# A change to a kernel

A Trainium2 kernel in Tile. Each change is traced through the code before it is run; then its result is given, and at the end why.

## The reference

~~~python
import math
import jax, jax.numpy as jnp
from jax import lax
import numpy as np
D_MODEL = 1024
BATCH = 1
SEQ = 512
DEPTH = 1
PLE_DIM = 256
CONV_CH = 512
CONV_WIDTH = 31
ATTN_HEADS = 4
ATTN_HD = 64
ATTN_VD = 2 * ATTN_HD
ATTN_QK = ATTN_HEADS * 2 * ATTN_HD
ATTN_W = ATTN_HEADS * ATTN_VD
POOL_CH = 512
POOL_WINDOWS = (2, 4, 8, 16)
POOL_GROUPS = 4
POOL_GC = POOL_CH // POOL_GROUPS
N_BRANCH = 3
D_FF = 4 * D_MODEL
REL_BUCKETS = 32
REL_MAX_DIST = 128
Q_BLOCK = 128
EPS = 1e-6
IN_SPLITS = (CONV_CH, CONV_CH, ATTN_QK, ATTN_QK, ATTN_W, POOL_CH, N_BRANCH * D_MODEL)
D_IN = CONV_CH * 2 + ATTN_QK * 2 + ATTN_W + POOL_CH + N_BRANCH * D_MODEL
kernel_name = "hybrid_gated_conv_diffattn_pool_block"
def rmsnorm(x, g):
    xf = x.astype(jnp.float32)
    y = xf * lax.rsqrt(jnp.mean(xf * xf, axis=-1, keepdims=True) + EPS) * g
    return y.astype(x.dtype)
def layernorm(x, g, b):
    xf = x.astype(jnp.float32)
    mu = jnp.mean(xf, axis=-1, keepdims=True)
    xc = xf - mu
    var = jnp.mean(xc * xc, axis=-1, keepdims=True)
    return (xc * lax.rsqrt(var + EPS) * g + b).astype(x.dtype)
def split_cols(t):
    out, off = [], 0
    for w in IN_SPLITS:
        out.append(t[..., off:off + w])
        off += w
    return out
def rel_bucket(dist):
    n = jnp.maximum(dist, 0)
    max_exact = REL_BUCKETS // 2
    nf = jnp.maximum(n, 1).astype(jnp.float32)
    large = max_exact + (jnp.log(nf / max_exact) / math.log(REL_MAX_DIST / max_exact)
                         * (REL_BUCKETS - max_exact)).astype(jnp.int32)
    large = jnp.minimum(large, REL_BUCKETS - 1)
    return jnp.where(n < max_exact, n, large)
def conv_module(a, b, w_dw, b_dw, ln_g, ln_b, w_pw):
    u = a * jax.nn.sigmoid(b)
    u = lax.conv_general_dilated(u, w_dw, window_strides=(1,),
                                 padding=[(CONV_WIDTH - 1, 0)],
                                 dimension_numbers=("NWC", "WIO", "NWC"),
                                 feature_group_count=CONV_CH) + b_dw
    u = jax.nn.silu(layernorm(u, ln_g, ln_b))
    return u @ w_pw
def diff_attention(q, k, v, rel_bias, lam_p, subln_g, lambda_init):
    B, S = q.shape[0], q.shape[1]
    lp = lam_p.astype(jnp.float32)
    lam = jnp.exp(jnp.sum(lp[0] * lp[1])) - jnp.exp(jnp.sum(lp[2] * lp[3])) + lambda_init
    q = q * (ATTN_HD ** -0.5)
    outs = []
    for start in range(0, S, Q_BLOCK):
        end = start + Q_BLOCK
        qb, kb, vb = q[:, start:end], k[:, :end], v[:, :end]
        logits = jnp.einsum("bqhmd,bkhmd->bhmqk", qb, kb).astype(jnp.float32)
        dist = jnp.arange(start, end)[:, None] - jnp.arange(end)[None, :]
        bias = rel_bias[rel_bucket(dist)].astype(jnp.float32)
        bias = jnp.transpose(bias, (2, 0, 1))[None, :, None]
        logits = jnp.where(dist >= 0, logits + bias, -1e30)
        probs = jax.nn.softmax(logits, axis=-1)
        attn = probs[:, :, 0] - lam * probs[:, :, 1]
        outs.append(jnp.einsum("bhqk,bkhe->bqhe", attn.astype(vb.dtype), vb))
    o = jnp.concatenate(outs, axis=1)
    o = rmsnorm(o, subln_g) * (1.0 - lambda_init)
    return o.reshape(B, S, ATTN_W)
def pool_mixer(u, w_group, scale, w_proj):
    B, S, _ = u.shape
    uf = u.astype(jnp.float32).reshape(B, S, POOL_GROUPS, POOL_GC)
    c = jnp.pad(jnp.cumsum(uf, axis=1), ((0, 0), (1, 0), (0, 0), (0, 0)))
    t = jnp.arange(S)
    groups = []
    for g, w in enumerate(POOL_WINDOWS):
        lo = jnp.maximum(t + 1 - w, 0)
        cnt = jnp.minimum(t + 1, w).astype(jnp.float32)[None, :, None]
        mean = (c[:, 1:, g] - c[:, lo, g]) / cnt
        groups.append(mean - uf[:, :, g])
    pooled = jnp.stack(groups, axis=2)
    y = jnp.einsum("bsgc,gcd->bsgd", pooled, w_group.astype(jnp.float32))
    y = (y.reshape(B, S, POOL_CH) * scale).astype(u.dtype)
    return y @ w_proj
def setup_inputs(seed: int = 0) -> dict:
    key = jax.random.key(seed)
    ks = jax.random.split(key, 32)
    f32 = jnp.float32
    def nrm(k, shape, fan_in):
        return jax.random.normal(k, shape, f32) * (fan_in ** -0.5)
    def gain(k, shape):
        return 1.0 + 0.05 * jax.random.normal(k, shape, f32)
    def small(k, shape):
        return 0.02 * jax.random.normal(k, shape, f32)
    L = DEPTH
    return {
        "x": jax.random.normal(ks[0], (BATCH, SEQ, D_MODEL), f32),
        "p": jax.random.normal(ks[1], (DEPTH, BATCH, SEQ, PLE_DIM), f32),
        "rel_bias": 0.5 * jax.random.normal(ks[2], (REL_BUCKETS, ATTN_HEADS), f32),
        "g_pre_mix": gain(ks[3], (L, D_MODEL)),
        "w_in": nrm(ks[4], (L, D_MODEL, D_IN), D_MODEL),
        "conv_dw_w": nrm(ks[5], (L, CONV_WIDTH, 1, CONV_CH), CONV_WIDTH),
        "conv_dw_b": small(ks[6], (L, CONV_CH)),
        "conv_ln_g": gain(ks[7], (L, CONV_CH)),
        "conv_ln_b": small(ks[8], (L, CONV_CH)),
        "w_conv_out": nrm(ks[9], (L, CONV_CH, D_MODEL), CONV_CH),
        "lam_p": 0.1 * jax.random.normal(ks[10], (L, 4, ATTN_HD), f32),
        "subln_g": gain(ks[11], (L, ATTN_VD)),
        "w_attn_out": nrm(ks[12], (L, ATTN_W, D_MODEL), ATTN_W),
        "pool_w": nrm(ks[13], (L, POOL_GROUPS, POOL_GC, POOL_GC), POOL_GC),
        "pool_scale": gain(ks[14], (L, POOL_CH)),
        "w_pool_out": nrm(ks[15], (L, POOL_CH, D_MODEL), POOL_CH),
        "w_out": nrm(ks[16], (L, D_MODEL, D_MODEL), D_MODEL),
        "g_post_mix": gain(ks[17], (L, D_MODEL)),
        "g_pre_mlp": gain(ks[18], (L, D_MODEL)),
        "w_mlp_in": nrm(ks[19], (L, D_MODEL, D_FF), D_MODEL),
        "w_mlp_out": nrm(ks[20], (L, D_FF, D_MODEL), D_FF),
        "g_post_mlp": gain(ks[21], (L, D_MODEL)),
        "w_ple_proj": nrm(ks[22], (L, PLE_DIM, D_MODEL), PLE_DIM),
        "w_ple_gate": nrm(ks[23], (L, D_MODEL, D_MODEL), D_MODEL),
    }
def reference(x, p, rel_bias, g_pre_mix, w_in, conv_dw_w, conv_dw_b, conv_ln_g, conv_ln_b,
              w_conv_out, lam_p, subln_g, w_attn_out, pool_w, pool_scale, w_pool_out,
              w_out, g_post_mix, g_pre_mlp, w_mlp_in, w_mlp_out, g_post_mlp,
              w_ple_proj, w_ple_gate):
    B, S, D = x.shape
    for i in range(DEPTH):
        lambda_init = 0.8 - 0.6 * math.exp(-0.3 * i)
        h = rmsnorm(x, g_pre_mix[i])
        ca, cb, q, k, v, pu, gl = split_cols(h @ w_in[i])
        y_conv = conv_module(ca, cb, conv_dw_w[i], conv_dw_b[i], conv_ln_g[i], conv_ln_b[i],
                             w_conv_out[i])
        o = diff_attention(q.reshape(B, S, ATTN_HEADS, 2, ATTN_HD),
                           k.reshape(B, S, ATTN_HEADS, 2, ATTN_HD),
                           v.reshape(B, S, ATTN_HEADS, ATTN_VD),
                           rel_bias, lam_p[i], subln_g[i], lambda_init)
        y_attn = o @ w_attn_out[i]
        y_pool = pool_mixer(pu, pool_w[i], pool_scale[i], w_pool_out[i])
        gates = jax.nn.sigmoid(gl).reshape(B, S, N_BRANCH, D)
        merged = gates[:, :, 0] * y_conv + gates[:, :, 1] * y_attn + gates[:, :, 2] * y_pool
        x = x + rmsnorm(merged @ w_out[i], g_post_mix[i])
        h = rmsnorm(x, g_pre_mlp[i])
        f = jnp.square(jax.nn.relu(h @ w_mlp_in[i])) @ w_mlp_out[i]
        x = x + rmsnorm(f, g_post_mlp[i])
        x = x + jax.nn.sigmoid(x @ w_ple_gate[i]) * (p[i] @ w_ple_proj[i])
    return x
_drawn_inputs = setup_inputs
def setup_inputs(seed=0):
    import zlib
    import numpy as np
    out = dict(_drawn_inputs(seed))
    spreads = {}
    factors = {'conv_dw_b': 3.995, 'conv_ln_g': 2.897, 'conv_ln_b': 8.0}
    for name, (base, spread) in spreads.items():
        noise = np.random.default_rng([zlib.crc32(name.encode()), seed]).standard_normal(out[name].shape)
        drawn = base * np.exp(spread * noise) if base else spread * noise
        out[name] = __import__('jax').numpy.asarray(drawn.astype(out[name].dtype))
    for name, factor in factors.items():
        out[name] = (out[name] * factor).astype(out[name].dtype)
    return out
~~~

## The kernel

This version passes the check below. Parts that the changes do not touch are left out, as marked.

~~~python
import math
from contextlib import ExitStack
import concourse.bass as bass
import concourse.tile as tile
from concourse import mybir
from concourse.masks import make_identity
from concourse._compat import with_exitstack
F32 = mybir.dt.float32
F32R = mybir.dt.float32r
AF = mybir.ActivationFunctionType
ALU = mybir.AluOpType
P = 128
S = 512
HALF = 256
D = 1024
KT = 8
DFF = 4096
NH = 4
CW = 31
WINDOWS = (2, 4, 8, 16)
# ... lines 21 to 27 stand in the diff
LN_G, LN_B, POOL_S = DW_B + 4, DW_B + 8, DW_B + 12
SUBLN = DW_B + 16
LAM = SUBLN + 1
CINV = LAM + 256
NPAR = CINV + 64
# ... lines 33 to 60 stand in the diff
    nc = tc.nc
    cp = ctx.enter_context(tc.tile_pool(name="cp", bufs=1))
    rawp = ctx.enter_context(tc.tile_pool(name="rawp", bufs=2))
# ... lines 64 to 73 stand in the diff
        uid[0] += 1
        return (pool or ap).tile([P, n], dt, tag=tag, name=f"{name}_{uid[0]}")
    def bank(tag="mm"):
        uid[0] += 1
        return ps.tile([P, S], F32, tag=tag, name=f"{tag}_{uid[0]}")
    def small(n, name):
        uid[0] += 1
        return sp.tile([P, n], F32, tag=f"{name}{n}", name=f"{name}_{uid[0]}", bufs=8)
    def mul_split(h, l, src, scale=1.0):
        nc.scalar.activation(out=h, in_=src, func=AF.Copy, scale=scale)
        nc.vector.scalar_tensor_tensor(out=l, in0=src, scalar=scale, in1=h.bitcast(F32),
                                       op0=ALU.mult, op1=ALU.subtract)
    def mm3(o, sh, sl, mh, ml, first, last):
        nc.tensor.matmul(out=o, lhsT=sh, rhs=mh, start=first, stop=False)
# ... lines 88 to 103 stand in the diff
    nc.sync.dma_start(out=oh_sb, in_=onehot)
    ident = cp.tile([P, P], F32, name="ident")
    make_identity(nc, ident)
    ones_col = cp.tile([P, 1], F32, name="ones_col")
    nc.vector.memset(ones_col, 1.0)
    mean_mat = cp.tile([P, P], F32, name="mean_mat")
    nc.vector.memset(mean_mat, 1.0 / S)
    neghalf = cp.tile([P, 4], F32, name="neghalf")
    nc.vector.memset(neghalf, -0.5)
    def pcol(c, n=1):
        return par_sb[:, c:c + n]
    def rstd_from(ssq, inv_n, n, name):
        c = small(n, name + "c")
        nc.vector.tensor_scalar(out=c, in0=ssq, scalar1=inv_n, scalar2=EPS, op0=ALU.mult, op1=ALU.add)
        r = small(n, name + "r")
        nc.gpsimd.tensor_tensor(out=r, in0=c, in1=neghalf[:, 0:n], op=ALU.pow)
        return r
    def rstd_pe(sq, lo, n, inv_n, rB, tag="at"):
        with tc.high_priority(offset=400):
            rstd_pe_(sq, lo, n, inv_n, rB, tag)
    def rstd_pe_(sq, lo, n, inv_n, rB, tag):
        b = bank(tag)
        for j in range(n):
            nc.tensor.matmul(out=b[:, j:j + 1], lhsT=sq[:, lo + j * P:lo + (j + 1) * P], rhs=ones_col,
                             start=True, stop=True)
        r = rstd_from(b[:, 0:n], inv_n, n, "pe")
        b2 = bank(tag)
        for j in range(n):
            nc.tensor.matmul(out=b2[:, j * P:(j + 1) * P], lhsT=r[:, j:j + 1].to_broadcast([P, P]),
                             rhs=ident, start=True, stop=True)
        nc.scalar.copy(out=rB[:, lo:lo + n * P], in_=b2[:, 0:n * P])
    scratch = {}
    def rstd_dma(sq, inv_n, name, tag="at"):
        with tc.high_priority(offset=400):
            return rstd_dma_(sq, inv_n, name, tag)
    def rstd_dma_(sq, inv_n, name, tag):
        b = bank(tag)
        nc.tensor.matmul(out=b[0:1, :], lhsT=ones_col, rhs=sq, start=True, stop=True)
        row = act_tile("row")[0:1, :]
        nc.scalar.copy(out=row, in_=b[0:1, :])
        d1 = dr.tile([1, S], F32, name=f"d1_{name}")
        d2 = dr.tile([P, 4], F32, name=f"d2_{name}")
        nc.gpsimd.dma_start(out=d1, in_=row)
        c4 = small(4, "c4")
        nc.gpsimd.dma_start(out=c4, in_=bass.AP(tensor=d1.tensor, offset=d1.offset, ap=[[4, P], [1, 4]]))
        r = rstd_from(c4, inv_n, 4, "dm")
        nc.gpsimd.dma_start(out=d2, in_=r)
        rB = act_tile("rB")
# ... lines 152 to 204 stand in the diff
        mul_split(h, l, x_t[kt], pcol(G_PRE_MIX + kt))
        xn.append((h, l))
    lam_t = cp.tile([P, 8], F32, name="lam_t")
    lam_s = cp.tile([P, 2, 64], F32, name="lam_s")
    for i in range(2):
        a0 = LAM + 128 * i
        nc.vector.tensor_tensor(out=lam_s[:, i, :], in0=pcol(a0, 64), in1=pcol(a0 + 64, 64), op=ALU.mult)
        nc.vector.reduce_sum(out=lam_t[:, i:i + 1], in_=lam_s[:, i, :], axis=mybir.AxisListType.X)
    nc.scalar.activation(out=lam_t[:, 2:4], in_=lam_t[:, 0:2], func=AF.Exp)
    nc.vector.tensor_tensor(out=lam_t[:, 4:5], in0=lam_t[:, 3:4], in1=lam_t[:, 2:3], op=ALU.subtract)
    nc.vector.tensor_scalar(out=lam_t[:, 5:6], in0=lam_t[:, 4:5], scalar1=-LAMBDA_INIT, scalar2=None, op0=ALU.add)
    neg_lam = lam_t[:, 5:6]
    sub_g = cp.tile([P, 1], F32, name="sub_g")
    nc.vector.tensor_scalar(out=sub_g, in0=pcol(SUBLN), scalar1=1.0 - LAMBDA_INIT, scalar2=None, op0=ALU.mult)
    rel_r = rawp.tile([NH, 640], F32, tag="raw", name="rel_r")
    nc.vector.memset(rel_r, NEG)
    b = bank("at")
    nc.tensor.matmul(out=b[0:NH, :], lhsT=rb_sb, rhs=oh_sb, start=True, stop=True)
    nc.scalar.copy(out=rel_r[:, 0:S], in_=b[0:NH, :])
    rel_d = dr.tile([NH, 640], F32, name="rel_d")
# ... lines 225 to 237 stand in the diff
        for b, sc in zip(bs, (ATT_SCALE, 1.0)):
            h, l = act_tile("qkh", F32R), act_tile("qkl", F32R)
            mul_split(h, l, b, sc)
            res.append((h, l))
        return res
    ATT_SCALE = 0.125
    v_hl = []
    o_hl = [None] * NH
    def load_bias(h):
        t = act_tile("bias")
        src = rep_d[h]
# ... lines 249 to 261 stand in the diff
            for ph in range(3):
                for m in range(2):
                    lhs = (qh, qh, ql)[ph][64 * m:64 * m + 64, qb * P:(qb + 1) * P]
# ... lines 265 to 283 stand in the diff
            nc.vector.tensor_tensor(out=c1, in0=rc[:, 1:2], in1=neg_lam, op=ALU.mult)
# ... lines 285 to 321 stand in the diff
    def evac_glu(bs):
        u = act_tile("u", n=S + CW - 1)
        nc.gpsimd.memset(u[:, 0:CW - 1], 0.0)
        sg = act_tile("sg")
        nc.scalar.activation(out=sg, in_=bs[1], func=AF.Sigmoid)
        nc.vector.tensor_tensor(out=u[:, CW - 1:], in0=bs[0], in1=sg, op=ALU.mult)
        return u
    def conv(ct, u):
        acc = act_tile("acc")
        w0 = DW_W + ct * CW
        nc.scalar.activation(out=acc, in_=u[:, 0:S], func=AF.Identity, scale=pcol(w0), bias=pcol(DW_B + ct))
        for k in range(1, CW):
            nc.vector.scalar_tensor_tensor(out=acc, in0=u[:, k:k + S], scalar=pcol(w0 + k), in1=acc,
                                           op0=ALU.mult, op1=ALU.add)
            yield 0.67
        c_acc[ct] = acc
    def conv_norm():
        def total(ts, name):
            t = act_tile(name)
            nc.vector.tensor_tensor(out=t, in0=ts[0], in1=ts[1], op=ALU.add)
            for z in ts[2:]:
                nc.vector.tensor_tensor(out=t, in0=t, in1=z, op=ALU.add)
            return t
        mu = bank("at")
        nc.tensor.matmul(out=mu, lhsT=mean_mat, rhs=total(c_acc, "csum"), start=True, stop=True)
        yield 1.8
        sqs = []
        for ct in range(4):
            nc.vector.tensor_tensor(out=c_acc[ct], in0=c_acc[ct], in1=mu, op=ALU.subtract)
            q = act_tile("csq")
            nc.scalar.activation(out=q, in_=c_acc[ct], func=AF.Square)
# ... lines 353 to 359 stand in the diff
            sg = act_tile("csg")
            nc.scalar.activation(out=sg, in_=a, func=AF.Sigmoid, scale=pcol(LN_G + ct), bias=pcol(LN_B + ct))
            nc.scalar.activation(out=a, in_=a, func=AF.Identity, scale=pcol(LN_G + ct), bias=pcol(LN_B + ct))
            nc.vector.tensor_tensor(out=a, in0=a, in1=sg, op=ALU.mult)
            hl = act_tile("ch", F32R), act_tile("cl", F32R)
            mul_split(*hl, a)
            c_hl[ct] = hl
            yield 1.9
    PADW = 16
    y_hl = [None] * 4
    pw_hl = []
    def evac_pool(bs):
        us = []
        for b in bs:
            u = act_tile("pu", n=PADW + S)
            nc.gpsimd.memset(u[:, 0:PADW], 0.0)
            nc.scalar.copy(out=u[:, PADW:], in_=b)
            us.append(u)
        return us
    def pool_group(g, u):
        w = WINDOWS[g]
        cur, step = u, 1
        while step < w:
            nxt = act_tile("win", n=PADW + S)
            lo = 2 * step - 1
            nc.vector.tensor_tensor(out=nxt[:, lo:], in0=cur[:, lo:], in1=cur[:, lo - step:PADW + S - step], op=ALU.add)
            cur, step = nxt, 2 * step
            yield 0.62
        d = act_tile("pd")
        nc.vector.scalar_tensor_tensor(out=d, in0=cur[:, PADW:], scalar=1.0 / w, in1=u[:, PADW:],
                                       op0=ALU.mult, op1=ALU.subtract)
        e = small(16, "pe")
        nc.vector.tensor_tensor(out=e[:, 0:w], in0=cur[:, PADW:PADW + w], in1=pcol(CINV + 16 * g, w), op=ALU.mult)
        nc.vector.tensor_tensor(out=d[:, 0:w], in0=e[:, 0:w], in1=u[:, PADW:PADW + w], op=ALU.subtract)
        h, l = act_tile("pdh", F32R), act_tile("pdl", F32R)
        mul_split(h, l, d)
        yield 1.6
        b = bank("at")
        wh, wl = pw_hl[0]
        mm3(b, wh[:, g * P:(g + 1) * P], wl[:, g * P:(g + 1) * P], h, l, True, True)
        hl = act_tile("yh", F32R), act_tile("yl", F32R)
# ... lines 401 to 448 stand in the diff
        return g
    ywt = [None]
    def y_mm(m, src):
        if m % 2 == 0:
            ywt[0] = next_chunk()
        wh, wl = ywt[0]
        b = bank()
        for kt in range(4):
            c0 = ((m % 2) * 4 + kt) * P
            mm3(b, wh[:, c0:c0 + P], wl[:, c0:c0 + P], *src[kt], kt == 0, kt == 3)
        return b
    def add_branch(m, g, b):
        with tc.high_priority(offset=300):
            if merged[m] is None:
                merged[m] = act_tile("merged")
                nc.vector.tensor_tensor(out=merged[m], in0=b, in1=g, op=ALU.mult)
            else:
# ... lines 466 to 494 stand in the diff
        hl = act_tile("mgh", F32R), act_tile("mgl", F32R)
        mul_split(*hl, merged[m])
        mg.append(hl)
    x_t = []
    for kt in range(KT):
        t = act_tile("x")
        nc.sync.dma_start(out=t, in_=xT[:, kt, :])
        x_t.append(t)
    HALVES = (slice(0, HALF), slice(HALF, S))
    def split_output(src, group, evac, done):
        cs = [next_chunk() for _ in range(4)]
        bs = [bank() for _ in range(4)]
        for kt in range(KT):
            for (wh, wl), b in zip(cs, bs):
                mm3(b, wh[:, kt * P:(kt + 1) * P], wl[:, kt * P:(kt + 1) * P], *src[kt], kt == 0, kt == KT - 1)
        for m in range(4):
            evac(m, bs[m], slice(0, S))
        cs = [next_chunk() for _ in range(4)]
        bs = [bank() for _ in range(4)]
        for hf in range(2):
            sl = HALVES[hf]
            for m in range(4):
                wh, wl = cs[m]
                for kt in range(KT):
                    mm3(bs[m][:, sl], wh[:, kt * P:(kt + 1) * P], wl[:, kt * P:(kt + 1) * P],
                        src[kt][0][:, sl], src[kt][1][:, sl], kt == 0, kt == KT - 1)
                evac(m + 4, bs[m], sl)
            done(hf)
    mix = [act_tile("mix") for _ in range(KT)]
    msum = act_tile("msum")
    def sum_squares(total, src, first, sl):
        if first:
            nc.scalar.activation(out=total[:, sl], in_=src, func=AF.Square)
        else:
            q = act_tile("sq")
            nc.scalar.activation(out=q[:, sl], in_=src, func=AF.Square)
            nc.vector.tensor_tensor(out=total[:, sl], in0=total[:, sl], in1=q[:, sl], op=ALU.add)
    def evac_mix(m, b, sl):
        sum_squares(msum, b[:, sl], m == 0, sl)
        nc.scalar.copy(out=mix[m][:, sl], in_=b[:, sl])
    xg = [(act_tile("xgh", F32R, "xn", xnp), act_tile("xgl", F32R, "xn", xnp)) for _ in range(KT)]
    mB = act_tile("mB")
    x1sum = act_tile("x1sum")
    def residual_half(hf, src, ssum, rB, gcol, xs):
        sl = HALVES[hf]
        rstd_pe(ssum, hf * HALF, 2, 1.0 / D, rB)
        for m in range(KT):
            nc.vector.scalar_tensor_tensor(out=src[m][:, sl], in0=src[m][:, sl], scalar=pcol(gcol + m),
                                           in1=rB[:, sl], op0=ALU.mult, op1=ALU.mult)
            nc.vector.tensor_tensor(out=xs[m][:, sl], in0=xs[m][:, sl], in1=src[m][:, sl], op=ALU.add)
            yield m, sl
    def mix_done(hf):
        for m, sl in residual_half(hf, mix, msum, mB, G_POST_MIX, x_t):
            mul_split(xg[m][0][:, sl], xg[m][1][:, sl], x_t[m][:, sl], pcol(G_PRE_MLP + m))
        for m in range(KT):
            sl = HALVES[hf]
            sum_squares(x1sum, x_t[m][:, sl], m == 0, sl)
    split_output(mg, None, evac_mix, mix_done)
    def side_by_side_halves(src):
        cs = [next_chunk() for _ in range(4)]
        bs = [bank() for _ in range(4)]
        for sl in HALVES:
            for kt in range(KT):
                for (wh, wl), b in zip(cs, bs):
                    mm3(b[:, sl], wh[:, kt * P:(kt + 1) * P], wl[:, kt * P:(kt + 1) * P],
                        src[kt][0][:, sl], src[kt][1][:, sl], kt == 0, kt == KT - 1)
        return bs
    def one_tile(src, tag="mm"):
        wh, wl = next_chunk()
        b = bank(tag)
        for kt in range(KT):
            mm3(b, wh[:, kt * P:(kt + 1) * P], wl[:, kt * P:(kt + 1) * P], *src[kt], kt == 0, kt == KT - 1)
        return b
    f = [act_tile("f") for _ in range(KT)]
# ... lines 569 to 571 left out
    def hidden(b):
        t = act_tile("t")
        nc.vector.scalar_tensor_tensor(out=t, in0=b, scalar=0.0, in1=rB2[0], op0=ALU.max, op1=ALU.mult)
        nc.scalar.activation(out=t, in_=t, func=AF.Square)
        hl = act_tile("sh", F32R), act_tile("sl", F32R)
        mul_split(*hl, t)
        return hl
    x2 = []
    def evac_f(m, b, sl):
        nc.vector.tensor_tensor(out=f[m][:, sl], in0=f[m][:, sl], in1=b[:, sl], op=ALU.add)
        sum_squares(fsum, f[m][:, sl], m == 0, sl)
    def f_done(hf):
        if not x2:
            x2.extend((act_tile("x2h", F32R, "xn", xnp), act_tile("x2l", F32R, "xn", xnp)) for _ in range(KT))
        for m, sl in residual_half(hf, f, fsum, fB, G_POST_MLP, x_t):
            mul_split(x2[m][0][:, sl], x2[m][1][:, sl], x_t[m][:, sl])
    for quarter in range(4):
        s_hl = []
        if quarter == 0:
            bs = side_by_side_halves(xg)
            rB2[0] = rstd_dma(x1sum, 1.0 / D, "x1")
            s_hl = [hidden(b) for b in bs]
            s_hl += [hidden(one_tile(xg, "at" if i < 2 else "mm")) for i in range(4)]
        else:
            s_hl = [hidden(one_tile(xg)) for _ in range(8)]
        if quarter < 3:
            for m in range(KT):
                b = one_tile(s_hl)
                if quarter == 0:
                    nc.scalar.copy(out=f[m], in_=b)
# ... lines 602 to 605 left out
    proj = []
    for m in range(KT):
        t = act_tile("proj2")
        nc.sync.dma_start(out=t, in_=proj_d[m])
        proj.append(t)
    def finish(m, b, sl):
        g = act_tile("pg")
        nc.scalar.activation(out=g[:, sl], in_=b[:, sl], func=AF.Sigmoid)
        nc.vector.tensor_tensor(out=g[:, sl], in0=g[:, sl], in1=proj[m][:, sl], op=ALU.mult)
        nc.vector.tensor_tensor(out=g[:, sl], in0=g[:, sl], in1=x_t[m][:, sl], op=ALU.add)
        nc.sync.dma_start(out=out[:, m, sl], in_=g[:, sl])
    for m, b in enumerate(side_by_side_halves(x2)):
        finish(m, b, slice(0, S))
    for m in range(4, KT):
        b = one_tile(x2, "at")
        finish(m, b, slice(0, S))
# ... lines 622 to 628 left out
def _layout(inp):
    import numpy as np
    g = {k: np.asarray(v) for k, v in inp.items()}
    f = np.float32
    def feat(a, n):
        return np.ascontiguousarray(a.T.reshape(n, P, S).transpose(1, 0, 2))
    def tiles(w):
        k, m = w.shape
        return w.reshape(k // P, P, m // P, P).transpose(2, 1, 0, 3)
    w_in = g["w_in"][0]
    cols = lambda a, n: w_in[:, a:a + n]
    m_tiles = lambda w: [t.reshape(P, -1) for t in tiles(w)]
    conv_a, conv_b = m_tiles(cols(0, 512)), m_tiles(cols(512, 512))
    q, k = m_tiles(cols(1024, 512)), m_tiles(cols(1536, 512))
    pool = m_tiles(cols(2560, 512))
    gates = m_tiles(cols(3072, 3072))
    v = cols(2048, 512).reshape(KT, P, 512).transpose(1, 0, 2)
    def pairs(w, n):
# ... lines 647 to 657 stand in the diff
    ch += [pw]
    for br, w in ((2, "w_pool_out"), (1, "w_attn_out")):
        y = pairs(g[w][0], 2)
        for i in range(4):
            ch += gates[br * 8 + 2 * i:br * 8 + 2 * i + 2] + [y[i]]
    ch += gates[0:8] + pairs(g["w_conv_out"][0], 2)
    ch += m_tiles(g["w_out"][0])
    w1 = m_tiles(g["w_mlp_in"][0])
    for i in range(4):
        ch += w1[8 * i:8 * i + 8] + m_tiles(g["w_mlp_out"][0][1024 * i:1024 * i + 1024])
    ch += m_tiles(g["w_ple_gate"][0])
    if len(ch) % 2:
        ch.append(np.zeros((P, 1024), f))
    wts = np.ascontiguousarray(np.stack(ch).reshape(-1, 2, P, 1024).transpose(0, 2, 1, 3).reshape(-1, P, 2048))
    par = np.zeros((P, NPAR), f)
    vec = lambda a: a.reshape(-1, P).T
# ... lines 674 to 677 left out
    par[:, DW_W:DW_W + 4 * CW] = dw.reshape(CW, 4, P).transpose(2, 1, 0).reshape(P, -1)
# ... lines 679 to 681 left out
    par[:, LAM:LAM + 256] = g["lam_p"][0].reshape(1, 256)
    for i, w in enumerate(WINDOWS):
        par[:, CINV + 16 * i:CINV + 16 * i + 16] = (f(1.0) / np.minimum(np.arange(16) + 1, w).astype(f))[None]
    onehot = np.zeros((32, S), f)
    onehot[_rel_bucket(S - 1 - np.arange(S)), np.arange(S)] = 1.0
    return [feat(g["x"][0], KT), feat(g["p"][0, 0], 2), wts, par, np.ascontiguousarray(g["rel_bias"]), onehot]
_INS = ["xT", "pT", "wts", "par", "rel_bias", "onehot"]
_OUTS = [((P, KT, S), "float32")]
def kernel(**inputs):
# ... lines 691 to 697 left out
    for name, a in zip(_INS, _layout(inputs)):
        arrays[f"in_{name}_dram"] = a
        args.append(nc.dram_tensor(f"in_{name}_dram", a.shape, _mybir.dt.from_np(a.dtype), kind="ExternalInput").ap())
    for i, (shape, dtype) in enumerate(_OUTS):
        dt = _mybir.dt.from_np(_np.dtype(dtype))
        args.append(nc.dram_tensor(f"out_{i}_dram", shape, dt, kind="ExternalOutput").ap())
# ... lines 704 to 707 left out
    return _np.ascontiguousarray(got.transpose(2, 1, 0).reshape(1, S, D))
~~~

## The check

Each version is built for the chip and then run in the instruction-level simulator with its race detector on. The run must end, and the outputs must be finite and agree with the reference within bounds. A version can fail by a data race, a semaphore race, a deadlock, NaN or inf, wrong values, a read of memory that it has not written, or a refusal by the build. The simulator fills memory that was never written with NaN and refuses most reads of bytes that still belong to an earlier tile. Tile gives a tile its slot at its first write; tiles of one tag take their slots in the order in which the code first writes them, while other ready work may be reordered; a deadlock over slots is found when the kernel is built.

## Change 1, to the kernel above

~~~diff
--- before.py
+++ after.py
@@ -21,7 +21,6 @@
 EPS = 1e-6
 NEG = -1e30
 LAMBDA_INIT = 0.8 - 0.6 * math.exp(-0.3 * 0)
-AHEAD = 4
 G_PRE_MIX, G_POST_MIX, G_PRE_MLP, G_POST_MLP = 0, 8, 16, 24
 DW_W = 32
 DW_B = DW_W + 4 * CW
@@ -33,28 +32,39 @@
 class Weights:
     def __init__(self, tc, wdram, raw_pool, hl_pool):
         self.tc, self.nc, self.w = tc, tc.nc, wdram
-        self.raw_pool, self.hl_pool = raw_pool, hl_pool
+        self.raw_pool = raw_pool
+        self.turns = [hl_pool] * 5
         self.n = wdram.shape[0] * 2
-        self.done = 0
-        self.tiles = {}
-        self.raw = None
+        self.loaded = self.done = 0
+        self.tiles, self.raw = {}, {}
+    def load(self, i):
+        while self.loaded <= min(i, self.n - 1):
+            c = self.loaded
+            if c % 2 == 0:
+                self.raw[c // 2] = self.raw_pool.tile([P, 2048], F32, tag="raw", name=f"raw{c}")
+            t = self.raw[c // 2]
+            if c < 2:
+                cols = slice(c * 1024, c * 1024 + 1024)
+                self.nc.sync.dma_start(out=t[:, cols], in_=self.w[0][:, cols])
+            elif c % 2 == 0:
+                self.nc.sync.dma_start(out=t, in_=self.w[c // 2])
+            self.loaded += 1
     def upto(self, i):
         nc = self.nc
         while self.done <= min(i, self.n - 1):
             c = self.done
+            pool = self.turns[c % len(self.turns)]
             with self.tc.high_priority(offset=1000):
-                if c % 2 == 0:
-                    self.raw = self.raw_pool.tile([P, 2048], F32, tag="raw", name=f"raw{c}")
-                    nc.sync.dma_start(out=self.raw, in_=self.w[c // 2])
-                src = self.raw[:, (c % 2) * 1024:(c % 2) * 1024 + 1024]
-                wh = self.hl_pool.tile([P, 1024], F32R, tag="wh", name=f"wh{c}")
-                wl = self.hl_pool.tile([P, 1024], F32R, tag="wl", name=f"wl{c}")
+                self.load(c)
+                src = self.raw[c // 2][:, (c % 2) * 1024:(c % 2) * 1024 + 1024]
+                wh = pool.tile([P, 1024], F32R, tag="wh", name=f"wh{c}")
+                wl = pool.tile([P, 1024], F32R, tag="wl", name=f"wl{c}")
                 nc.scalar.copy(out=wh, in_=src)
                 nc.vector.tensor_tensor(out=wl, in0=src, in1=wh.bitcast(F32), op=ALU.subtract)
             self.tiles[c] = (wh, wl)
             self.done += 1
     def get(self, i):
-        self.upto(i + AHEAD)
+        self.upto(i + len(self.turns) - 1)
         return self.tiles[i]
 @with_exitstack
 def block_kernel(ctx: ExitStack, tc: tile.TileContext, xT, pT, wts, par, rel_bias, onehot, out):
@@ -64,10 +74,11 @@
     hlp = ctx.enter_context(tc.tile_pool(name="hlp", bufs=5))
     xnp = ctx.enter_context(tc.tile_pool(name="xnp", bufs=16))
     ap = ctx.enter_context(tc.tile_pool(name="ap", bufs=42))
-    atp = ctx.enter_context(tc.tile_pool(name="atp", bufs=4))
     sp = ctx.enter_context(tc.tile_pool(name="sp", bufs=4))
+    atp_ctx = ExitStack()
     ps = ctx.enter_context(tc.tile_pool(name="ps", bufs=4, space=bass.MemoryType.PSUM))
     dr = ctx.enter_context(tc.tile_pool(name="dr", bufs=1, space=bass.MemoryType.DRAM))
+    atp = atp_ctx.enter_context(tc.tile_pool(name="atp", bufs=4))
     W = Weights(tc, wts, rawp, hlp)
     uid = [0]
     def act_tile(name, dt=F32, tag="a", pool=None, n=S):
@@ -88,16 +99,16 @@
         nc.tensor.matmul(out=o, lhsT=sh, rhs=ml, start=False, stop=False)
         nc.tensor.matmul(out=o, lhsT=sl, rhs=mh, start=False, stop=last)
     p_sb = [act_tile("p") for _ in range(2)]
-    for kt in range(2):
-        nc.sync.dma_start(out=p_sb[kt], in_=pT[:, kt, :])
-    W.upto(1)
+    nc.sync.dma_start(out=p_sb[0], in_=pT[:, 0, :])
+    W.load(0)
+    nc.sync.dma_start(out=p_sb[1], in_=pT[:, 1, :])
+    x_t = [act_tile("x") for _ in range(KT)]
     par_sb = cp.tile([P, NPAR], F32, name="par_sb")
+    for kt in range(KT):
+        nc.sync.dma_start(out=x_t[kt], in_=xT[:, kt, :])
+        if kt == 3:
+            W.load(1)
     nc.sync.dma_start(out=par_sb, in_=par)
-    x_t = []
-    for kt in range(KT):
-        t = act_tile("x")
-        nc.sync.dma_start(out=t, in_=xT[:, kt, :])
-        x_t.append(t)
     rb_sb = cp.tile([32, NH], F32, name="rb_sb")
     nc.sync.dma_start(out=rb_sb, in_=rel_bias)
     oh_sb = act_tile("oh_sb")[0:32, :]
@@ -152,53 +163,69 @@
         nc.gpsimd.dma_start(out=rB, in_=bass.AP(tensor=d2.tensor, offset=d2.offset, ap=[[0, P], [1, S]]))
         return rB
     streams = []
-    def pump(budget):
-        while budget > 0 and streams:
+    credit = [0.0]
+    def run(g):
+        try:
+            return next(g)
+        except StopIteration:
+            if g in streams:
+                streams.remove(g)
+            return None
+    def tick(us):
+        credit[0] += us
+        blocked = 0
+        while credit[0] > 0 and streams and blocked < len(streams):
             g = streams.pop(0)
-            try:
-                budget -= next(g)
-                streams.append(g)
-            except StopIteration:
-                pass
+            streams.append(g)
+            c = run(g)
+            if c is None:
+                blocked += 1
+            else:
+                blocked = 0
+                credit[0] -= c
+        credit[0] = min(credit[0], 0.0)
     def drain(*gens):
         for g in gens:
-            for _ in g:
-                pass
-            if g in streams:
-                streams.remove(g)
+            while g in streams:
+                c = run(g)
+                assert c is not None or g not in streams
     chunk = [0]
     def next_chunk():
         c = W.get(chunk[0])
         chunk[0] += 1
         return c
-    W.upto(2)
+    W.upto(0)
     p_hl = []
     for kt in range(2):
         h, l = act_tile("ph", F32R), act_tile("pl", F32R)
         mul_split(h, l, p_sb[kt])
         p_hl.append((h, l))
-    proj_d = dr.tile([KT, P, S], F32, name="proj_d")
-    for m in range(KT):
-        if m % 4 == 0:
-            wh, wl = next_chunk()
-        b = bank()
-        for kt in range(2):
-            c0 = ((m % 4) * 2 + kt) * P
-            mm3(b, wh[:, c0:c0 + P], wl[:, c0:c0 + P], *p_hl[kt], kt == 0, kt == 1)
-        t = act_tile("proj")
-        nc.scalar.copy(out=t, in_=b)
-        nc.sync.dma_start(out=proj_d[m], in_=t)
     ssum = act_tile("ssum")
-    for kt in range(KT):
+    def add_square(kt):
         if kt == 0:
             nc.scalar.activation(out=ssum, in_=x_t[0], func=AF.Square)
         else:
             q = act_tile("sq")
             nc.scalar.activation(out=q, in_=x_t[kt], func=AF.Square)
             nc.vector.tensor_tensor(out=ssum, in0=ssum, in1=q, op=ALU.add)
+    proj_d = dr.tile([KT, P, S], F32, name="proj_d")
+    for m in range(KT):
+        if m % 4 == 0:
+            W.upto(m // 4)
+            wh, wl = W.tiles[m // 4]
+            chunk[0] += 1
+        b = bank()
+        for kt in range(2):
+            c0 = ((m % 4) * 2 + kt) * P
+            mm3(b, wh[:, c0:c0 + P], wl[:, c0:c0 + P], *p_hl[kt], kt == 0, kt == 1)
+        add_square(m)
+        t = act_tile("proj")
+        nc.vector.tensor_copy(out=t, in_=b)
+        nc.gpsimd.dma_start(out=proj_d[m], in_=t)
     rB = act_tile("rB")
     rstd_pe(ssum, 0, 4, 1.0 / D, rB)
     xn = []
+    W.upto(3)
     for kt in range(KT):
         h, l = act_tile("xnh", F32R, "xn", xnp), act_tile("xnl", F32R, "xn", xnp)
         nc.vector.tensor_tensor(out=x_t[kt], in0=x_t[kt], in1=rB, op=ALU.mult)
@@ -225,13 +252,14 @@
     nc.sync.dma_start(out=rel_d, in_=rel_r)
     rep_d = dr.tile([NH, P, 640], F32, name="rep_d")
     nc.sync.dma_start(out=rep_d, in_=bass.AP(tensor=rel_d.tensor, offset=rel_d.offset, ap=[[640, NH], [0, P], [1, 640]]))
-    def project(n, evac):
+    def project(n, evac, rate=0.6):
         cs = [next_chunk() for _ in range(n)]
         bs = [bank() for _ in range(n)]
         for kt in range(KT):
             for (wh, wl), b in zip(cs, bs):
                 mm3(b, wh[:, kt * P:(kt + 1) * P], wl[:, kt * P:(kt + 1) * P], *xn[kt], kt == 0, kt == KT - 1)
-        with tc.high_priority(offset=300):
+            tick(0.65 * n * rate)
+        with tc.high_priority(offset=100):
             return evac(bs)
     def evac_qk(bs):
         res = []
@@ -249,13 +277,12 @@
         nc.sync.dma_start(out=t, in_=bass.AP(tensor=src.tensor, offset=src.offset + P - 1, ap=[[639, P], [1, S]]))
         return t
     biases = [load_bias(0)]
-    def attention(h, qk):
-        (qh, ql), (kh, kl) = qk
-        bias = biases[h]
-        if h + 1 < NH:
-            biases.append(load_bias(h + 1))
-        ob = None
-        for qb in range(4):
+    qk = []
+    def attention():
+        state = {}
+        def logits(i):
+            h, qb = divmod(i, 4)
+            (qh, ql), (kh, kl) = qk[h]
             n = (qb + 1) * P
             nn = max(n, HALF)
             lg = [bank("at") for _ in range(2)]
@@ -265,19 +292,20 @@
                     rhs = (kh, kl, kh)[ph][64 * m:64 * m + 64, 0:nn]
                     nc.tensor.matmul(out=lg[m][:, 0:nn], lhsT=lhs, rhs=rhs, start=ph == 0, stop=ph == 2)
             mx, sm = small(2, "mx"), small(2, "sm")
-            e = []
+            e = [act_tile("lg") for _ in range(2)]
             for m in range(2):
-                t = act_tile("lg")
-                nc.vector.tensor_tensor_reduce(out=t[:, 0:n], in0=lg[m][:, 0:n], in1=bias[:, S - n:S],
+                nc.vector.tensor_tensor_reduce(out=e[m][:, 0:n], in0=lg[m][:, 0:n], in1=biases[h][:, S - n:S],
                                                op0=ALU.add, op1=ALU.max, scale=1.0, scalar=-3.0e38,
                                                accum_out=mx[:, m:m + 1])
-                e.append(t)
             nm = small(2, "nm")
             nc.vector.tensor_scalar(out=nm, in0=mx, scalar1=-1.0, scalar2=None, op0=ALU.mult)
             for m in range(2):
                 nc.scalar.activation(out=e[m][:, 0:n], in_=e[m][:, 0:n], func=AF.Exp, bias=nm[:, m:m + 1],
                                      accum_out=sm[:, m:m + 1])
-            yield 2.2 * n / S + 0.2
+            state[i] = (e, sm)
+        def combine(i):
+            n = (i % 4 + 1) * P
+            e, sm = state[i]
             rc = small(2, "rc")
             nc.vector.reciprocal(out=rc, in_=sm)
             c1 = small(1, "c1")
@@ -285,37 +313,72 @@
             nc.scalar.activation(out=e[0][:, 0:n], in_=e[0][:, 0:n], func=AF.Copy, scale=rc[:, 0:1])
             nc.vector.scalar_tensor_tensor(out=e[0][:, 0:n], in0=e[1][:, 0:n], scalar=c1, in1=e[0][:, 0:n],
                                            op0=ALU.mult, op1=ALU.add)
+        def transpose(i):
+            qb = i % 4
+            e = state.pop(i)[0][0]
             tp = bank("at")
             for j in range(qb + 1):
-                nc.tensor.transpose(out=tp[:, j * P:(j + 1) * P], in_=e[0][:, j * P:(j + 1) * P], identity=ident)
-            nk = qb + 1 + (qb % 2 == 0)
+                nc.tensor.transpose(out=tp[:, j * P:(j + 1) * P], in_=e[:, j * P:(j + 1) * P], identity=ident)
             if qb % 2 == 0:
                 uid[0] += 1
-                at = [atp.tile([P, 4, HALF], F32R, tag="at", name=f"at{i}_{uid[0]}") for i in range(2)]
-                for t in at:
-                    nc.gpsimd.memset(t[:, nk - 1, 0:P].bitcast(F32), 0.0)
+                state["at"] = [atp.tile([P, 4, HALF], F32R, tag="at", name=f"at{z}_{uid[0]}") for z in range(2)]
+                for t in state["at"]:
+                    nc.gpsimd.memset(t[:, qb + 1, 0:P].bitcast(F32), 0.0)
             c0 = (qb % 2) * P
-            dst = [t[:, 0:qb + 1, c0:c0 + P] for t in at]
-            mul_split(dst[0], dst[1], tp[:, 0:n].rearrange("p (j q) -> p j q", q=P))
-            yield 0.8 * n / S + 0.7 * n / S + 0.2
-            if qb % 2 == 0:
-                continue
-            if ob is None:
-                ob = bank("at")
+            dst = [t[:, 0:qb + 1, c0:c0 + P] for t in state["at"]]
+            mul_split(dst[0], dst[1], tp[:, 0:(qb + 1) * P].rearrange("p (j q) -> p j q", q=P))
+        def values(i):
+            h, qb = divmod(i, 4)
+            if qb == 1:
+                state["ob"] = bank("at")
+            ob, at = state["ob"], state["at"]
             q0 = (qb - 1) * P
-            for j in range(nk):
+            for j in range(qb + 1):
                 vh, vl = (t[:, h * P:(h + 1) * P] for t in v_hl[j])
-                mm3(ob[:, q0:q0 + HALF], vh, vl, at[0][:, j, :], at[1][:, j, :], j == 0, j == nk - 1)
-        sq, o = act_tile("osq"), act_tile("o")
-        nc.scalar.activation(out=sq, in_=ob, func=AF.Square)
-        nc.scalar.copy(out=o, in_=ob)
-        yield 0.1
-        rB = rstd_dma(sq, 1.0 / P, f"sub{h}")
-        yield 0.1
-        nc.vector.scalar_tensor_tensor(out=o, in0=o, scalar=sub_g, in1=rB, op0=ALU.mult, op1=ALU.mult)
-        hl = act_tile("oh", F32R), act_tile("ol", F32R)
-        mul_split(*hl, o)
-        o_hl[h] = hl
+                mm3(ob[:, q0:q0 + HALF], vh, vl, at[0][:, j, :], at[1][:, j, :], j == 0, j == qb)
+            if qb == 3:
+                sq, o = act_tile("osq"), act_tile("o")
+                nc.scalar.activation(out=sq, in_=ob, func=AF.Square)
+                nc.scalar.copy(out=o, in_=ob)
+                state["o"] = (sq, o)
+        def normalize(h):
+            sq, o = state["o"]
+            rB = rstd_dma(sq, 1.0 / P, f"sub{h}")
+            state["fin", h] = (o, rB)
+        def finish(h):
+            o, rB = state.pop(("fin", h))
+            nc.vector.scalar_tensor_tensor(out=o, in0=o, scalar=sub_g, in1=rB, op0=ALU.mult, op1=ALU.mult)
+            hl = act_tile("oh", F32R), act_tile("ol", F32R)
+            mul_split(*hl, o)
+            o_hl[h] = hl
+        n = 4 * NH
+        for i in range(n + 3):
+            h, qb = divmod(i, 4)
+            if i < n:
+                while len(qk) <= h:
+                    yield None
+                if qb == 0 and h + 1 < NH:
+                    biases.append(load_bias(h + 1))
+                logits(i)
+                yield 2.5 * (qb + 1) / 4 + 0.2
+            if 0 < i <= n:
+                combine(i - 1)
+                yield 0.66 * ((i - 1) % 4 + 1) / 4 + 0.2
+            if 2 < i <= n + 2 and (i - 3) % 2 == 1:
+                values(i - 3)
+                yield 0.3
+                if (i - 3) % 4 == 3:
+                    normalize((i - 3) // 4)
+                    yield 0.3
+            if 1 < i <= n + 1:
+                transpose(i - 2)
+                yield 0.66 * ((i - 2) % 4 + 1) / 4 + 0.1
+            if i % 4 == 1 and i >= 9:
+                finish((i - 9) // 4)
+                yield 1.4
+        for z in range(6):
+            yield 1.0
+        finish(NH - 1)
         yield 1.4
     c_acc = [None] * 4
     c_hl = [None] * 4
@@ -353,7 +416,8 @@
             sqs.append(q)
         yield 2.5
         rB = rstd_dma(total(sqs, "csq2"), 1.0 / S, "ln")
-        yield 1.8
+        for z in range(12):
+            yield 1.0
         for ct in range(4):
             a = c_acc[ct]
             nc.vector.tensor_tensor(out=a, in0=a, in1=rB, op=ALU.mult)
@@ -401,48 +465,43 @@
         mul_split(*hl, b, pcol(POOL_S + g))
         y_hl[g] = hl
         yield 0.7
-    qk0 = project(2, evac_qk)
-    cs = [next_chunk() for _ in range(4)]
-    bs = [bank() for _ in range(4)]
-    for kt in range(KT):
-        wh, wl = cs[kt // 2]
-        c0 = (kt % 2) * S
-        for tb in range(4):
-            sh, sl = (t[:, tb * P:(tb + 1) * P] for t in xn[kt])
-            mm3(bs[tb], sh, sl, wh[:, c0:c0 + S], wl[:, c0:c0 + S], kt == 0, kt == KT - 1)
-    with tc.high_priority(offset=300):
-        for b in bs:
-            hl = act_tile("vh", F32R), act_tile("vl", F32R)
-            mul_split(*hl, b)
-            v_hl.append(hl)
-    att = [attention(0, qk0)]
+    def project_v():
+        cs = [next_chunk() for _ in range(4)]
+        bs = [bank() for _ in range(4)]
+        for kt in range(KT):
+            wh, wl = cs[kt // 2]
+            c0 = (kt % 2) * S
+            for tb in range(4):
+                sh, sl = (t[:, tb * P:(tb + 1) * P] for t in xn[kt])
+                mm3(bs[tb], sh, sl, wh[:, c0:c0 + S], wl[:, c0:c0 + S], kt == 0, kt == KT - 1)
+            tick(0.65 * 4 * 0.6)
+        with tc.high_priority(offset=100):
+            for b in bs:
+                hl = act_tile("vh", F32R), act_tile("vl", F32R)
+                mul_split(*hl, b)
+                v_hl.append(hl)
     conv_g = []
-    streams.append(att[0])
-    STEP = 3.4
     for i in range(4):
         u = project(2, evac_glu)
         conv_g.append(conv(i, u))
         streams.append(conv_g[i])
-        pump(2 * STEP)
-        if i < 3:
-            qk = project(2, evac_qk)
-            drain(att[i])
-            att.append(attention(i + 1, qk))
-            streams.insert(0, att[i + 1])
-            pump(2 * STEP)
+        qk_i = project(2, evac_qk)
+        if i == 0:
+            project_v()
+            att_g = attention()
+            streams.append(att_g)
+        qk.append(qk_i)
     pus = project(4, evac_pool)
-    pw = next_chunk()
-    pw_hl.append(pw)
+    pw_hl.append(next_chunk())
     pools = [pool_group(g, u) for g, u in enumerate(pus)]
-    for g in pools:
-        streams.insert(0, g)
-    pump(4 * STEP)
+    streams.extend(pools)
     merged = [None] * KT
     def gate_mm():
         wh, wl = next_chunk()
         b = bank()
         for kt in range(KT):
             mm3(b, wh[:, kt * P:(kt + 1) * P], wl[:, kt * P:(kt + 1) * P], *xn[kt], kt == 0, kt == KT - 1)
+            tick(0.65 * 0.5)
         g = act_tile("gate")
         with tc.high_priority(offset=300):
             nc.scalar.activation(out=g, in_=b, func=AF.Sigmoid)
@@ -466,29 +525,28 @@
                 nc.vector.tensor_tensor(out=g, in0=b, in1=g, op=ALU.mult)
                 nc.vector.tensor_tensor(out=merged[m], in0=merged[m], in1=g, op=ALU.add)
     for br in range(2):
-        if br == 0:
-            drain(*pools)
-            src = y_hl
-        else:
-            drain(*att)
-            src = o_hl
         for m in range(0, KT, 2):
             gs = [gate_mm(), gate_mm()]
+            if m == 0:
+                drain(*(pools if br == 0 else [att_g]))
             for i in range(2):
-                add_branch(m + i, gs[i], y_mm(m + i, src))
-            pump(3 * STEP - 2.5)
+                add_branch(m + i, gs[i], y_mm(m + i, y_hl if br == 0 else o_hl))
+                tick(1.0)
     gs = []
     norm_g = None
     for m in range(KT):
-        gs.append(gate_mm())
-        pump(STEP)
-        if not streams and norm_g is None:
+        if norm_g is None and not any(g in streams for g in conv_g):
             norm_g = conv_norm()
             streams.append(norm_g)
+        gs.append(gate_mm())
     drain(*conv_g)
     if norm_g is None:
         norm_g = conv_norm()
+        streams.append(norm_g)
     drain(norm_g)
+    atp_ctx.close()
+    hlp2 = ctx.enter_context(tc.tile_pool(name="hlp2", bufs=2))
+    W.turns = [hlp] * 5 + [hlp2] * 2
     mg = []
     for m in range(KT):
         add_branch(m, gs[m], y_mm(m, c_hl))
@@ -647,11 +705,10 @@
         t = tiles(w)
         return [t[i:i + n].transpose(1, 0, 2, 3).reshape(P, -1) for i in range(0, len(t), n)]
     ch = pairs(g["w_ple_proj"][0], 4)
-    ch += [q[0], k[0]] + [v[:, 2 * i:2 * i + 2].reshape(P, -1) for i in range(4)]
     for i in range(4):
-        ch += [conv_a[i], conv_b[i]]
-        if i < 3:
-            ch += [q[i + 1], k[i + 1]]
+        ch += [conv_a[i], conv_b[i], q[i], k[i]]
+        if i == 0:
+            ch += [v[:, 2 * j:2 * j + 2].reshape(P, -1) for j in range(4)]
     ch += pool
     pw = np.zeros((P, 1024), f)
     pw[:, :512] = g["pool_w"][0].transpose(1, 0, 2).reshape(P, 512)
~~~

### Trace

1. Hunks in order.
   - `Weights`: `AHEAD` goes, `load` is split out, and a `turns` list picks the pool (tags "raw", "wh", "wl").
   - `atp` moves above `sp` under its own ExitStack.
   - Input DMAs are reordered. Chunks 0 and 1 load as column halves.
   - `pump` becomes `tick`, `run` and `drain`.
   - The projection of p interleaves with `add_square`. Its evacuation is on Vector and its store on gpsimd.
   - `project` ticks inside its kt loop.
   - Attention becomes one pipelined generator over 16 (head, block) pairs.
   - `conv_norm` yields more.
   - `project_v` comes later, and the pools join the streams.
   - `atp` closes before conv's output and `hlp2` opens.
   - `_layout` reorders its chunks.

2. Raw loads. `load(0)` creates raw0 and fills columns 0:1024. `load(1)` at kt == 3 fills 1024:2048. `upto(0)` and `upto(1)` each read only their own half. For c = 2 the whole row pair is loaded, and c = 3 only increments `loaded`. `rel_r` is the third "raw" tile with two slots. It waits for raw0, whose two readers are already in the code by `W.upto(1)`. raw4 waits for raw2, which `W.upto(3)` has read. No byte is unwritten here.

3. Does the chunk order agree? The layout holds ple 0-1, then a0 b0 q0 k0 v×4 as 2-9, then a,b,q,k three times as 10-21, pool 22-25 and pw 26. The code takes 0 and 1 by `W.tiles[m // 4]` with `chunk[0] += 1`, giving 2. Then come glu (2,3), qk (4,5), `project_v` (6-9) and glu 10. The pool takes 22-25 and `pw_hl` takes 26. Gate, gate, y then repeats to 50, gates 51-58, conv_out from 59. The drain between gates and `y_mm` takes no chunk. The orders agree.

4. Attention indices. i=0: logits 0. i=1: logits 1, combine 0. i=2: logits 2, combine 1, transpose 0. i=4: logits 4, combine 3, values 1, transpose 2. `values(1)` reads `state["at"]` made by transpose 0 and filled by transpose 1 at i=3. It precedes transpose 2, which replaces the pair. `values(3)` at i=6 precedes transpose 4. The last trips are i=17 (combine 15 at 16, transpose 15) and i=18 (`values(15)`, `normalize(3)`). `finish` runs at 9, 13 and 17 for heads 0, 1, 2, then `finish(NH - 1)`. `normalize` ran at 6, 10, 14, 18, so each "fin" key exists. `state["ob"]` is replaced at i=8, after head 0's copies at i=6. Every name is set before it is read.

5. Values loop: qb is odd, so `range(qb + 1)` equals the old nk. The memset at `qb + 1` for even qb zeroes block 1 or 3, columns 0:128, which the odd block's pass reads. The start of the second group clears bits of the whole `ob` bank, but the first group has finished and PSUM data stay, as the Trainium skill says in its PSUM page. The bank is safe.

6. Generators. The first glu ticks find no stream and `min(credit[0], 0.0)` discards the credit. `yield None` occurs only while `len(qk) <= h`. At the drain all four heads are appended, so the assert holds. A conv leaves `streams` only on StopIteration, after `c_acc[ct] = acc`, so `conv_norm` finds all four.

7. Question: do 42 slots of tag "a" suffice when four heads' q/k lie ahead of attention? Running the credits by hand, attention stands after combine 7 when the first branch drains the pools. Live: v 8, q/k of heads 2 and 3 8, biases 2, e 4 (6, 7, both of 8), o and rB 2, acc 4, u 3. That is 31. Adding pu 4, gates 2 and first wins 4 makes 41. Draining a pool adds one `nxt` or `d` (42), frees pu and win, adds h and l (42), then frees d. It fits exactly.

8. The following trips exceed that in code order. At gate 7 of the first branch the count is v 8, q/k 8, biases 2, e 5, oh/ol 2, acc 4, u 3, y 8, merged 6, gates 2 = 48. Is this a cycle? First writes keep tag order, but releases by ready work may move ahead. The u tiles go when the conv chains run, needing no new "a" tile. Combine 9 frees one e tile. The matmuls of `y_mm(6)` and `y_mm(7)` need only two "mm" banks and release the eight y tiles. What can remain is about 36.

9. The write after merged[6] is merged[7], before `values(7)` writes osq and o. Remaining in code order: v 8, q/k 8, biases 2, e 4 (8, 9, both of 10), oh/ol 2, acc 4, u 3, merged 7, gate 1: 39. The write makes 40. After `values(7)`, the four "at" banks hold N1's row sum, two logits and one transpose, which is enough. Before merged[7], all eight y tiles go with `y_mm(7)`'s matmuls. The drain of attention adds two output tiles per head and frees four q/k tiles, so the count falls.

10. Weight slots. pw (26) stays held until the pools' matmuls. Chunk 31 needs a slot that pw or a later chunk frees, and the pools drain before chunk 29 is used. At the switch, `done` is 63. Then 63-67 go to hlp and 68, 69 to hlp2. Any four chunks needed together fit, and a later chunk only waits for an earlier chunk's matmuls.

11. Space. atp holds 4 × 4096 = 16384 bytes. hlp2 holds 2 tags × 2 × 4096 = 16384. atp is the last SBUF pool opened, so closing it respects the stack. Every atp reader lies in the drained attention, so Tile has accessors to wait on for the reused bytes.

12. Operands. `tensor_copy` on Vector reads PSUM and writes fp32 SBUF. The gpsimd DMA is SBUF to DRAM with no cast. The later sync read of `proj_d` is ordered through the DRAM tile. `add_square(m)` covers kt 0..7 before `rstd_pe`. Streams take only "at" banks while projections hold up to four "mm" banks, eight in total. Logits' first phase starts both banks separately, so no open group is cleared.

13. Weighing: indices, chunk order, values and space all close. The riskiest access is the first write of gates and merged tiles in tag "a" with 48 live in code order. It is closed by conv steps, combine 9 and the matmuls of `y_mm(6)` and `y_mm(7)`, which need no new "a" slot. The forecast is a pass, with a slot deadlock at build as the residual risk.

Verdict before the run: it passes the check (chance of passing: 82 in 100).

### Result

The version passed the check.

## Why change 1 passed

A near version gave wrong values:

~~~text
output 0 (1, 512, 1024): relative error 7.991e-01 (under 2e-2 is asked for); farthest at (0, 156, 721): 3.8247740268707275 for -3.4892213344573975
~~~

From that version to this one:

~~~diff
--- before.py
+++ after.py
@@ -706,9 +706,8 @@
         return [t[i:i + n].transpose(1, 0, 2, 3).reshape(P, -1) for i in range(0, len(t), n)]
     ch = pairs(g["w_ple_proj"][0], 4)
-    ch += [q[0], k[0]] + [v[:, 2 * i:2 * i + 2].reshape(P, -1) for i in range(4)]
     for i in range(4):
-        ch += [conv_a[i], conv_b[i]]
-        if i < 3:
-            ch += [q[i + 1], k[i + 1]]
+        ch += [conv_a[i], conv_b[i], q[i], k[i]]
+        if i == 0:
+            ch += [v[:, 2 * j:2 * j + 2].reshape(P, -1) for j in range(4)]
     ch += pool
     pw = np.zeros((P, 1024), f)
~~~

`next_chunk()` takes weight chunks by position only, so the order in which the code asks for them must equal the order in which `_layout` packs them. This rule comes from the code.

Chunks 0 and 1 are the ple projection. The loop then calls `project(2, evac_glu)` for 2 and 3, `project(2, evac_qk)` for 4 and 5, and at `i == 0` `project_v()` for 6 to 9. The next three trips take 10 to 21. The packed line `ch += [conv_a[i], conv_b[i], q[i], k[i]]`, with v appended under `if i == 0:`, gives that order. Pool follows at 22 to 25 and `pw` at 26.

The near version keeps the old packing beside the new consumer. Chunks 2 and 3 are then q[0] and k[0], used as the convolution's a and b. Chunks 4 and 5 are v chunks used as q and k, and the v projection takes two v chunks with conv_a[0] and conv_b[0]. The mismatch goes on through chunk 21, and both packings meet again at chunk 22. Every chunk is [P, 1024] and written, so nothing faults and every value is finite. The message accordingly reports only a relative error of 7.991e-01.

Slots of tag "a" were the other risk. The pass shows that the build found no deadlock there.

On a chip. No chip run of this version is shown, and a pass in the simulator leaves that open.

The trace in hindsight. Step 3 decided it: it matched both orders up to conv_out at 59, the property that the near version breaks.

One false item is in step 1: "`atp` moves above `sp`". It moves below `sp`, after `dr`, as step 11's "last SBUF pool opened" requires.

The sums of 31, 41, 48 and 39 add up. Steps 7 to 9, however, rest on a hand-run credit state whose working is not shown, and on a guess about how far the scheduler moves releases ahead. The result settles that no slot deadlock occurs; the live counts themselves are not run.

Step 10 leaves out that the request for chunk 27 already creates chunk 31's tiles, before the pools drain in code. The pass settles that doubt too.

To carry over. When a change reorders projections whose weights come from a positional stream like `next_chunk()`, number the chunks on the consuming side and in the host packing, and compare them up to the point where the two orders must meet again.
